# A change to a kernel

A Trainium2 kernel in raw Bass. Each change is traced through the code before it is run; then its result is given, and at the end why.

## The inputs

From the reference program:

~~~python
D_MODEL = 1024
BATCH = 1
SEQ = 256
DEPTH = 2
CHUNK = 64
Q_BLOCK = 128
ROPE_THETA = 500000.0
HEAD_DIM = 64
MLA_HEADS = 8
DIFF_HEADS = 4
FOX_HEADS = 4
D_MIX = (MLA_HEADS + DIFF_HEADS + FOX_HEADS) * HEAD_DIM
MLA_Q_RANK = 384
MLA_KV_RANK = 256
MLA_NOPE = 64
MLA_ROPE = 32
MLA_V = HEAD_DIM
DIFF_QK = HEAD_DIM // 2
DIFF_V = HEAD_DIM
DIFF_ROT = DIFF_QK // 4
DIFF_W = DIFF_HEADS * HEAD_DIM
FOX_W = FOX_HEADS * HEAD_DIM
IN_SPLITS = (MLA_Q_RANK, MLA_KV_RANK, MLA_ROPE,
             DIFF_W, DIFF_W, DIFF_W,
             FOX_W, FOX_W, FOX_W, FOX_HEADS)
IN_COLS = MLA_Q_RANK + MLA_KV_RANK + MLA_ROPE + 3 * DIFF_W + 3 * FOX_W + FOX_HEADS
N_EXPERTS = 16
N_GROUPS = 4
GROUP_SIZE = N_EXPERTS // N_GROUPS
TOP_K = 2
D_EXPERT = 512
DEEPNORM_ALPHA = (2 * DEPTH) ** 0.25
DEEPNORM_BETA = (8 * DEPTH) ** -0.25
LN_EPS = 1e-5
RMS_EPS = 1e-6
NEG_INF = -1e30
F32 = jnp.float32
D_FF = 2816
FFN_RESIDUAL = 0.5
SSD_HEADS = 16
SSD_HEAD_DIM = 64
SSD_GROUPS = 2
WINDOW = 128
def setup_inputs(seed=0):
    out = dict(first_inputs(seed))
    for name, value in second_inputs(seed + 1).items():
        if name != "x":
            out[name + "_2"] = value
    return out
def setup_inputs(seed=0):
    import zlib
    import numpy as np
    out = dict(_drawn_inputs(seed))
    spreads = {}
    factors = {'mla_q_norm_g': 8.0,
     'mla_kv_norm_g': 3.213,
     'diff_lam_k1': 3.323,
     'diff_subln_g': 2.715,
     'mem_norm_2': 7.332,
     'mem_knorm_2': 8.0,
     'ssd_conv_b_2': 3.858,
     'attn_bqkv_2': 4.569,
     'attn_qnorm_2': 7.84,
     'attn_knorm_2': 8.0,
     'attn_sinks_2': 18.825,
     'attn_bo_2': 4.142,
     'xattn_norm_2': 8.0,
     'xattn_qnorm_2': 8.0}
    for name, (base, spread) in spreads.items():
        noise = np.random.default_rng([zlib.crc32(name.encode()), seed]).standard_normal(out[name].shape)
        drawn = base * np.exp(spread * noise) if base else spread * noise
        out[name] = jnp.asarray(drawn.astype(out[name].dtype))
    for name, factor in factors.items():
        out[name] = (out[name] * factor).astype(out[name].dtype)
    return out
~~~

## The kernel

This version passes the check below. Parts that the changes do not touch are left out, as marked.

~~~python
# ... lines 1 to 4 stand in the diff
import concourse.bass as bass
from concourse import mybir
F32 = mybir.dt.float32
F32R = mybir.dt.float32r
I32 = mybir.dt.int32
ACT = mybir.ActivationFunctionType
ALU = mybir.AluOpType
AXX = mybir.AxisListType.X
D, T, DEPTH, HD = 1024, 256, 2, 64
F, NE, FE = 2816, 16, 512
# ... lines 15 to 24 left out
def constants():
    p = np.arange(128)
    out = {}
    out["ident"] = np.eye(128)
    out["zto"] = np.concatenate([np.zeros((128, 128)), (p[:, None] <= p[None, :]) * 1.0, np.ones((128, 128))], axis=1)
# ... lines 30 to 41 left out
def mask_constants():
    c = constants()
    return np.concatenate([c["ident"], c["mchunk"], c["mframe"]], axis=1)
# ... lines 45 to 65 left out
        at, i = 64 * (h % 2) + 32 * (h // 2 % 2), h // 4
# ... lines 67 to 77 left out
    at, out = 0, {}
# ... lines 79 to 100 left out
    at = 0
# ... lines 102 to 155 left out
STREAM += [("mem_wkv", sizes_moving(D, 2 * D)), ("ffn10", [CW] * len(plan_gated(F // 128))),
# ... lines 157 to 165 left out
        at, cols = 0, {}
# ... lines 167 to 196 left out
def pack_small(i):
    f = np.float32
    out = {"const": np.concatenate(list(constants().values()), axis=1).astype(f)}
# ... lines 200 to 232 left out
class Dry:
# ... lines 234 to 237 left out
class Clerk:
# ... lines 239 to 245 left out
    def tick(self, *keys, sem=None, by=1):
        sem = sem or self.name
        self.n[sem] += by
        for key in keys:
            self.K.at[key] = Mark(sem, self.n[sem])
        return self.K.sem[sem], by
# ... lines 252 to 254 left out
    def need(self, *keys):
        out = []
        for key in keys:
            if key is None or self.dry:
                continue
            if isinstance(key, list):
                out += self.need(*key)
                continue
            sem, value = key if isinstance(key, Mark) else self.K.at[key]
            if value > self.seen.get(sem, 0):
                self.seen[sem] = value
                out.append((self.K.sem[sem], value))
        return out
# ... lines 268 to 280 left out
        after = Counter(c.n)
# ... lines 282 to 308 left out
def woven(steps, width):
    going, left = [], list(steps)
    while going or left:
        if len(going) < width and left:
            going.append(left.pop(0))
        for gen in list(going):
# ... lines 315 to 325 left out
    at = 0
# ... lines 327 to 333 left out
def ordered(plan, steps):
    for x in plan:
# ... lines 336 to 338 left out
def placed(plan):
    steps, places = [], []
    for x in plan:
# ... lines 342 to 346 left out
def bc(ap, axis, n):
    ap = ap.unsqueeze(axis)
    shape = list(ap.shape)
    shape[axis] = n
    return ap.broadcast_to(shape)
def r3(ap, b):
    return ap.rearrange("p (a b) -> p a b", b=b)
# ... lines 354 to 359 stand in the diff
        def sb(name, n, dt=F32):
            return ctx.enter_context(nc.sbuf_tensor(name, [128, n], dt))
        self.stage = [sb(f"stage{i}", CW // 2) for i in range(2 * NS)]
        self.hi = [sb(f"hi{i}", CW, F32R) for i in range(NR)]
        self.lo = [sb(f"lo{i}", CW, F32R) for i in range(NR)]
# ... lines 365 to 380 left out
        self.bank = [ctx.enter_context(nc.psum_tensor(f"bank{i}", [128, 512], F32)) for i in range(8)]
# ... lines 382 to 384 left out
        self.at = {}
        self.ident = self.c("ident")
        self.zto = self.c("zto")
        self.tri, self.ones = self.zto[:, 128:256], self.zto[:, 256:384]
# ... lines 389 to 409 left out
    def row(self, stage, name):
# ... lines 411 to 414 left out
    def room(self, at, n, count=None):
        if count is None:
            return self.scr[:, at:at + n]
        return [self.scr[:, at + i * n:at + (i + 1) * n] for i in range(count)]
# ... lines 419 to 421 left out
        name, at, n = self.chunks[i]
# ... lines 423 to 459 left out
    def moving_pe(self, t, c, S, name, Kd, N, ready, free, src=None, turned=False, pairs=PAIRS, wide=512, quarters=False):
# ... lines 461 to 464 left out
        for n0, w, k0, n in plan_moving(Kd, N, wide):
# ... lines 466 to 469 left out
            early = turned and n0 == 0
# ... lines 471 to 509 left out
    def pair_pe(self, t, c, S, name, f, bank, ready, free, turned=False):
        i = c.chunk(name)
        hi, lo = self.hi[i % NR], self.lo[i % NR]
        for x in c.need(("hi", i, 1), ("lo", i, 1), free, None if turned else ready):
# ... lines 514 to 523 left out
        if turned:
# ... lines 525 to 530 left out
        part(1, range(8)).then_inc(*c.tick(("used", i), (S, "prod", f), sem="used"))
    def quad_pe(self, t, c, S, name, f, ready, free):
# ... lines 533 to 546 left out
        m.then_inc(*c.tick(("used", i), *([(S, "prod", f - 1), (S, "prod", f)] if f % 2 else []), sem="used"))
    def turn_pe(self, t, c, S, tag, src, kts, ready, free, b0=4, strip=None):
        strip = strip or (lambda tt, k: src(tt)[:, k * 128:(k + 1) * 128])
        for n, k0 in enumerate(range(0, kts, 2)):
# ... lines 551 to 554 left out
            for j in range(kk):
                for tt in range(2):
                    m = t.transpose(bank[:, j * T + tt * 128:j * T + tt * 128 + 128],
                                    strip(tt, k0 + j), self.ident)
            m.then_inc(*c.tick((S, tag, "tp", n)))
    def turn_act(self, a, c, S, tag, kts, scale=None, free=None, hi=None, b0=4):
# ... lines 561 to 573 left out
    def turn_dve(self, v, c, S, tag, kts, scale=None, free=None, hi=None, lo=None, b0=4):
# ... lines 575 to 592 left out
    def turned(S, tag, kts=8):
        return [(S, tag, "lo", n) for n in range((kts + 1) // 2)]
# ... lines 595 to 608 left out
    def ln_pow(self, g, c, S):
        for tt in range(2):
# ... lines 611 to 613 left out
            g.tensor_tensor(st[:, 15:16], st[:, 14:15], self.c("half")[:, :1], ALU.pow).then_inc(*c.tick((S, "rstd", tt)))
    def ln_scaled(self, v, c, S, src):
        for tt in range(2):
# ... lines 617 to 628 left out
    def ln_turn_pe(self, t, c, S, tag, before, src, free):
        for tt in range(2):
            for n in range(4):
                for w in c.need((before, "scaled", tt), free[n]):
                    t.wait_ge(*w)
                for j in range(2):
                    m = t.transpose(self.bank[4 + n][:, j * T + tt * 128:j * T + tt * 128 + 128],
                                    src[tt][:, (2 * n + j) * 128:(2 * n + j + 1) * 128], self.ident)
                m.then_inc(*c.tick((S, tag, "tp", n)))
    def rms_act(self, a, c, S, tag, src, groups, width, ready, col, junk):
        for i in range(groups):
            for w in c.need(ready, c.last):
                a.wait_ge(*w)
            a.activation(junk[:, :width], src[:, i * width:(i + 1) * width], ACT.Square,
# ... lines 643 to 653 left out
    def rms_x_act(self, a, c, S, src, ready, junk):
        for tt in range(2):
            self.rms_act(a, c, S, ("n", tt), src[tt], 1, D, ready[tt], 64 + 8 * tt, junk)
    def rms_x_dve(self, v, c, S, src, out):
        for tt in range(2):
# ... lines 659 to 664 left out
        for tt in range(2):
            self.rms_pool(g, c, S, ("n", tt), 1, 64 + 8 * tt)
    @staticmethod
    def normed(S):
        return [(S, "xn", 0), (S, "xn", 1)]
    @staticmethod
# ... lines 671 to 673 left out
    def heads_pe(self, t, c, S, tag, src, n, width, ready, banks, free):
        for m, part in enumerate(self.blocks(n)):
# ... lines 676 to 678 left out
            for j, (i, tt) in enumerate(part):
                ins = t.transpose(bank[0:width, j * 128:(j + 1) * 128], src(tt, i), self.ident)
            ins.then_inc(*c.tick((S, tag, "tp", m)))
    def heads_act(self, a, c, S, tag, n, width, dst, banks, p0=0, free=None):
# ... lines 683 to 690 left out
    def heads_dve(self, v, c, S, tag, n, width, dst, banks, p0=0, free=None):
# ... lines 692 to 701 left out
    @staticmethod
# ... lines 703 to 711 left out
    def attention_pe(self, t, c, S, units, ready, free, sc, pt, lean=False, order=None):
        for u, p in order or self.parts(len(units)):
# ... lines 714 to 716 left out
            if p == 0:
                for w in c.need(unit.get("ready", ready), (S, "o" if lean else "exp", u - 2) if u > 1 else free[u]):
# ... lines 719 to 721 left out
                for j in range(H if "scores" in unit else 0):
                    bank = self.bank[PAIRS[u % 2][j // per]]
                    if "mask" in unit and j % per == 0:
                        hb = min(per, H - j)
                        t.matmul(bank[:, :hb * nk], self.identr, bc(unit["mask"], 1, hb), start=True, stop=False)
# ... lines 727 to 729 left out
            elif p == 3:
                for n in range(H * nt // 4):
# ... lines 732 to 734 left out
                    for q in range(4):
                        at = (4 * n + q) * 128
                        m = t.transpose(self.bank[4 + n][:, q * 128:(q + 1) * 128], sc[u % 2][:, at:at + 128], self.ident)
# ... lines 738 to 756 left out
    def attention_dve(self, v, c, S, units, pt, st2=None, lean=False, order=None):
        for u, p in order or self.parts(len(units)):
# ... lines 759 to 803 left out
            elif p == 4:
                hp = 512 // dv
                for i in range((H + hp - 1) // hp):
                    hb = min(hp, H - i * hp)
                    ps = r3(self.bank[PAIRS[u % 2][i] if lean else 6 + (u + i) % 2][:, :hb * dv], dv)
                    rr = bc(s[:, i * hp:i * hp + hb], 2, dv)
# ... lines 810 to 825 left out
    def attention_act(self, a, c, S, units, sc, pt, order=None):
# ... lines 827 to 843 left out
                    a.wait_ge(*w)
                a.activation(pt[u % 2][:, 0:512], self.bank[4][:, :], ACT.Copy).then_inc(*c.tick((S, "pt", u, 0)))
            yield
    def gated_pe(self, t, c, S, name, plan, ready, turned, free4, free0, aside=None, quad=False):
        nf = max(f for k, f in plan if k == "gu") + 1
# ... lines 849 to 860 stand in the diff
                continue
            i = c.chunk(name)
            hi, lo = self.hi[i % NR], self.lo[i % NR]
            for w in c.need(("hi", i, 1), ("lo", i, 1), [(S, "alo", f + j) for j in range(2)],
                            free0 if f == 0 else None):
                t.wait_ge(*w)
            last = f + 2 == nf
            for tt in range(2):
                for j, half in [(j, h) for h in range(2) for j in range(2)] if last else [(j, h) for j in range(2) for h in range(2)]:
                    at = ((f + j) % 4) * T + tt * 128
                    xs = slice(at, at + 128)
                    ws = slice(j * D + half * 512, j * D + half * 512 + 512)
                    out = self.bank[tt * 2 + half][:, :]
                    t.matmul(out, self.ahi[:, xs], hi[:, ws], start=(f + j == 0), stop=False)
                    t.matmul(out, self.ahi[:, xs], lo[:, ws], start=False, stop=False)
                    m = t.matmul(out, self.alo[:, xs], hi[:, ws], start=False, stop=(f + j == nf - 1))
# ... lines 877 to 895 stand in the diff
                a.activation(self.ahi[:, sl], val[f % 4], ACT.Copy).then_inc(*c.tick((S, "ahi", f)))
            if aside:
                aside(f)
    def gated_pool(self, g, c, S, plan, at, gate, aside=None):
        sil = self.room(at, T, 4)
        for kind, f in plan:
            if kind == "gu":
                for w in c.need((S, "sil", f)):
                    g.wait_ge(*w)
# ... lines 905 to 923 stand in the diff
                    *c.tick((S, "alo", f)))
            if aside:
                aside(f)
    def add_dve(self, v, c, S, name, pair_turn, bias=None, split=True):
        turn, n0, w, full = pair_turn
# ... lines 929 to 932 left out
        for tt in range(2):
# ... lines 934 to 945 left out
    @staticmethod
    def xs(S):
        return [(S, "x", 0), (S, "x", 1)]
    def half_squares_act(self, a, c, S, before, junk):
        for tt in range(2):
            for half in range(2):
                col = 64 + 8 * tt + 2 * half
                for w in c.need((before, "y", tt, half), c.last):
                    a.wait_ge(*w)
                a.activation(junk, self.x(tt)[:, half * 512:half * 512 + 512], ACT.Square, scale=1.0 / 32,
# ... lines 956 to 961 left out
    def rstd(self, tt):
        return self.st[:, 65 + 8 * tt:66 + 8 * tt]
    def rms_turn_act(self, a, c, S, before, gain, at):
        self.half_squares_act(a, c, S, before, self.room(at + 2 * D, 512))
        self.turn_act(a, c, S, "n", 8, scale=gain)
    def rms_turn_dve(self, v, c, S, before, gain, at):
        xn = self.room(at, D, 2)
        for tt in range(2):
            self.half_means_dve(v, c, S, tt)
            for w in c.need((S, ("n", tt), "r")):
                v.wait_ge(*w)
            v.tensor_scalar(xn[tt], self.x(tt), self.rstd(tt), None, ALU.mult).then_inc(*c.tick((S, "xn", tt)))
        self.turn_dve(v, c, S, "n", 8, scale=gain)
    def rms_turn_pe(self, t, c, S, at, free):
        xn = self.room(at, D, 2)
        self.turn_rows_pe(t, c, S, "n", xn, self.normed(S), free)
    def turn_rows_pe(self, t, c, S, tag, src, ready, free):
        for tt in range(2):
            for n in range(4):
                for w in c.need(ready[tt], free[n]):
                    t.wait_ge(*w)
                for j in range(2):
                    m = t.transpose(self.bank[4 + n][:, j * T + tt * 128:j * T + tt * 128 + 128],
                                    src[tt][:, (2 * n + j) * 128:(2 * n + j + 1) * 128], self.ident)
                m.then_inc(*c.tick((S, tag, "tp", n)))
    def raw_turn_pe(self, t, c, S, before, free):
        for n in range(4):
            for tt in range(2):
                for w in c.need((before, "y", tt, n // 2), free[n]):
                    t.wait_ge(*w)
                for j in range(2):
                    m = t.transpose(self.bank[4 + n][:, j * T + tt * 128:j * T + tt * 128 + 128],
                                    self.x(tt)[:, (2 * n + j) * 128:(2 * n + j + 1) * 128], self.ident)
            m.then_inc(*c.tick((S, "n", "tp", n)))
    def raw_turn_act(self, a, c, S, before, gain, junk):
        self.turn_act(a, c, S, "n", 8, scale=gain)
        self.half_squares_act(a, c, S, before, junk)
    def raw_turn_dve(self, v, c, S, gain):
        self.turn_dve(v, c, S, "n", 8, scale=gain)
        for tt in range(2):
            self.half_means_dve(v, c, S, tt)
# ... lines 1003 to 1008 left out
        for tt in range(2):
# ... lines 1010 to 1024 left out
        at = q_at + 4096
        proj = self.room(0, IN_COLS, 2)
        R = {"proj": proj, "q": self.room(q_at, 768, 2), "kf": self.room(q_at + 1536, 768, 2),
             "v": self.room(q_at + 3072, 512, 2), "att": self.room(at, 1024, 4),
             "qT": self.room(at + 4096, 8 * T), "kT": self.room(at + 6144, 8 * T),
             "fqT": self.room(at + 8192, 4 * T), "fkT": self.room(at + 9216, 4 * T), "y": self.room(at + 8192, D, 2)}
# ... lines 1031 to 1037 left out
    @staticmethod
    def col(proj, tt, n):
        return proj[tt][:, IN_AT[n]:IN_AT[n] + IN_PARTS[n]]
    def mixer_units(self, l, S):
        R = self.mixer_rooms()
# ... lines 1043 to 1045 left out
        def unit(tt, heads, out, m, kT_, qT_, p0, p1, **kw):
# ... lines 1047 to 1049 left out
            def scores(t, out, h, last):
                fox = kw.get("fox")
# ... lines 1052 to 1064 left out
        for tt, hs in ((0, range(8)), (1, range(4)), (1, range(4, 8))):
            units.append(unit(tt, list(hs), R["o_diff"], 128, kT, qT, 96, 128, scale=32 ** -0.5, lam=self.lam[:, 2:3],
                              ready=[self.heads(S, "dq", 8), self.heads(S, "dk", 8)],
                              v=vals(lambda k: col(k, "dv"), hs[0] // 2, 2)))
        for tt in (0, 1):
            units.append(unit(tt, list(range(4)), R["o_fox"], 384, fkT, fqT, 0, 64, scale=0.125, shift=cum[tt], fox=True,
                              ready=[self.heads(S, "fq", 4), self.heads(S, "fk", 4), (S, "cum"), (S, "lb")],
                              v=vals(lambda k: col(k, "fv"), 0)))
        for tt, hs in ((0, range(8)), (1, range(4)), (1, range(4, 8))):
            units.append(unit(tt, list(hs), R["o_mla"], 128, kT, qT, 0, 96, scale=96 ** -0.5,
# ... lines 1075 to 1084 left out
        for tt in range(2):
            self.rms_act(a, c, S, ("dn", tt), o[tt], 4, 64, (S, "o", 2), 80 + 8 * tt, self.gb_[:, 1088:1152])
    def diff_means_dve(self, v, c, S):
        for tt in range(2):
            self.rms_dve(v, c, S, ("dn", tt), 4, 64, 1e-6, 80 + 8 * tt)
    def diff_pow(self, g, c, S):
        for tt in range(2):
            self.rms_pool(g, c, S, ("dn", tt), 4, 80 + 8 * tt)
    def diff_scaled_dve(self, v, c, l, S, o):
        lam_init = 0.8 - 0.6 * math.exp(-0.3 * l)
        for tt in range(2):
# ... lines 1096 to 1098 left out
            v.tensor_tensor(x, x, bc(self.st[:, col + 4:col + 8], 2, 64), ALU.mult).then_inc(*c.tick())
            for w in c.need(c.last):
                v.wait_ge(*w)
            v.scalar_tensor_tensor(x, x, 1.0 - lam_init, bc(self.row("mla", "subln"), 1, 4),
                                   ALU.mult, ALU.mult).then_inc(*c.tick((S, "dn", tt)))
    def mixer_pe(self, t, c, l):
        S, (before, ln, src) = f"mix{l}", self.before_mixer(l)
        R = self.mixer_rooms()
# ... lines 1107 to 1110 left out
        for w in c.need("const" if l == 0 else joined(before)):
            t.wait_ge(*w)
        self.ln_turn_pe(t, c, S, "x", before, src, [None] * 4)
        x = self.turned(S, "x")
        for i, _ in enumerate(self.moving_pe(t, c, S, wi_a, D, 1024, x, [(None, None)] * 2, turned=True)):
# ... lines 1116 to 1122 left out
        def side():
            yield from self.moving_pe(t, c, S, wi_b, D, 1024, x, [dk[2:4]], pairs=two)
# ... lines 1125 to 1129 left out
            yield from self.moving_pe(t, c, S, wi_c, D, IN_COLS - 2048, x, [self.heads(S, "fk", 4)], pairs=two)
# ... lines 1131 to 1134 left out
            t.matmul(self.bank[6][:, 4:8], self.ones, lf[0], start=True, stop=False)
# ... lines 1136 to 1166 left out
        S, (before, ln, src) = f"mix{l}", self.before_mixer(l)
        R = self.mixer_rooms()
# ... lines 1169 to 1300 left out
        for tt in range(2):
# ... lines 1302 to 1331 left out
    def mixer_dve(self, v, c, l):
        S, (before, ln, src) = f"mix{l}", self.before_mixer(l)
        R = self.mixer_rooms()
        proj, q, kf, vv, qT, kT, y = (R[n] for n in ("proj", "q", "kf", "v", "qT", "kT", "y"))
        col = lambda tt, i: self.col(proj, tt, i)
        row = lambda n: self.row("mla", n)
# ... lines 1338 to 1366 left out
        def scaled(g, n, gain, at):
            for tt in range(2):
# ... lines 1369 to 1371 left out
                v.scalar_tensor_tensor(col(tt, n), col(tt, n), r, row(gain), ALU.mult, ALU.mult).then_inc(
                    *c.tick((S, "lat", g)))
        for i, _ in enumerate(proj_in(wi_a, 1024, 0)):
            if i == 0:
                lam, prod = self.lam, R["att"][3][:, 0:64]
# ... lines 1377 to 1379 left out
                v.tensor_tensor(prod, self.rows[:, a:a + 64], self.rows[:, b:b + 64], ALU.mult).then_inc(*c.tick())
                for w in c.need(c.last):
                    v.wait_ge(*w)
                v.tensor_reduce(lam[:, 0:2], r3(prod, 32), AXX, ALU.add).then_inc(*c.tick((S, "lam0")))
# ... lines 1384 to 1401 left out
        def side():
            lf = [self.st[:, 0:4], self.st[:, 4:8]]
            both, tmp = self.st[:, 0:8], self.st[:, 16:24]
            for i, _ in enumerate(proj_in(wi_b, 1024, 1024)):
                if i == 0:
                    self.ln_x(v, c, before, src, 1, "ln_in" if l == 0 else (before, "ln"))
                if i == 3:
                    for tt in range(2):
                        for w in c.need((S, wi_b, "ev", 1, tt)):
                            v.wait_ge(*w)
                        v.tensor_tensor(lf[tt], col(tt, "ff"), row("fb"), ALU.add).then_inc(*c.tick())
# ... lines 1413 to 1421 left out
            for _ in proj_in(wi_c, IN_COLS - 2048, 2048):
# ... lines 1423 to 1427 left out
                for tt in range(2):
                    v.tensor_scalar(r3(R["lb"][tt], 128), bc(lf[tt], 2, 128), -8.0, None, ALU.mult).then_inc(*c.tick((S, "lb")))
# ... lines 1430 to 1436 left out
            for tt in range(2):
# ... lines 1438 to 1441 left out
                v.tensor_copy(r3(kf[tt], 96)[:, :, 64:96], bc(col(tt, "kr"), 1, 8)).then_inc(*c.tick((S, "kroped")))
# ... lines 1443 to 1502 left out
        S = f"mix{l}"
        R = self.mixer_rooms()
        for i, at in ((0, 64), (1, 72)):
# ... lines 1506 to 1514 left out
        R = {"es": self.room(0, 2048), "xT": self.room(2048, 8 * T), "mm": self.room(4096, D, 2)}
# ... lines 1516 to 1532 left out
    def moe_pe(self, t, c, l):
        S, R = f"moe{l}", self.moe_rooms(l)
# ... lines 1535 to 1537 left out
        for tt in range(2):
# ... lines 1539 to 1549 left out
        t.matmul(bk[:, 8:12], self.ones, grp[:, 4:8], start=False, stop=True).then_inc(*c.tick((S, "places")))
        arms(t, c, self.flag[0:1, 0:1], (S, "flag"), lambda: self.compact_pe(t, c, l), lambda: self.dense_pe(t, c, l), S)
        if l == DEPTH - 1:
            self.turn_pe(t, c, S, "mm", lambda tt: R["mm"][tt], 8, joined(S), [None] * 4)
            for _ in self.moving_pe(t, c, S, "mem_wkv", D, 2 * D, self.turned(S, "mm"), [(joined(S), joined(S))] * 2,
                                    turned=True):
# ... lines 1556 to 1558 left out
        S, R = f"moe{l}", self.moe_rooms(l)
# ... lines 1560 to 1564 left out
        for tt in range(2):
# ... lines 1566 to 1592 left out
        S, R = f"moe{l}", self.moe_rooms(l)
# ... lines 1594 to 1601 left out
    def first_max(self, v, c, mx, out, x, order, n):
# ... lines 1603 to 1607 left out
        v.tensor_tensor(r3(out, n), r3(x, n), bc(mx, 2, n), ALU.is_equal).then_inc(*c.tick())
        for w in c.need(c.last):
            v.wait_ge(*w)
        v.tensor_tensor(r3(out, n), r3(out, n), bc(order, 1, 2), ALU.mult).then_inc(*c.tick())
# ... lines 1612 to 1616 left out
        v.tensor_tensor(r3(out, n), r3(out, n), bc(mx, 2, n), ALU.is_equal).then_inc(*c.tick())
    def moe_dve(self, v, c, l):
        S, R = f"moe{l}", self.moe_rooms(l)
# ... lines 1620 to 1627 left out
        for tt in range(2):
# ... lines 1629 to 1633 left out
        v.tensor_tensor(r3(bi, 16), r3(sc, 16), bc(self.row("moe", "rb"), 1, 2), ALU.add).then_inc(*c.tick())
# ... lines 1635 to 1679 left out
        for tt in range(2):
# ... lines 1681 to 1700 left out
        S, R = f"moe{l}", self.moe_rooms(l)
# ... lines 1702 to 1711 left out
    def gates_dve(self, v, c, V, l):
        S, R = f"moe{l}", self.moe_rooms(l)
# ... lines 1714 to 1718 left out
        v.tensor_tensor(r3(t1, 4), r3(bi, 4), bc(grp, 2, 4), ALU.mult).then_inc(*c.tick())
        for w in c.need(c.last):
            v.wait_ge(*w)
        v.tensor_tensor(r3(t1, 4), r3(t1, 4), bc(t38, 2, 4), ALU.add).then_inc(*c.tick())
# ... lines 1723 to 1741 left out
        v.tensor_tensor(r3(oh, 16), r3(t2, 16), bc(mx, 2, 16), ALU.mult).then_inc(*c.tick((V, "gates")))
    def dense_pe(self, t, c, l):
        S, R = f"moe{l}", self.moe_rooms(l)
# ... lines 1745 to 1747 left out
        for tt in range(2):
# ... lines 1749 to 1761 left out
        S, R = f"moe{l}", self.moe_rooms(l)
# ... lines 1763 to 1769 left out
    def dense_dve(self, v, c, l):
        S, R = f"moe{l}", self.moe_rooms(l)
# ... lines 1772 to 1785 left out
        self.gated_dve(v, c, V, f"exp{l}", plan_experts(), R["dense"], gate=True, quad=True,
                       aside=lambda f: self.mem_norm(v, c, V, l, f))
        for tt in range(2):
# ... lines 1789 to 1798 left out
        S, R = f"moe{l}", self.moe_rooms(l)
# ... lines 1800 to 1804 left out
    def compact_pe(self, t, c, l):
        S, R = f"moe{l}", self.moe_rooms(l)
# ... lines 1807 to 1839 left out
        for kind, f in plan_experts():
# ... lines 1841 to 1862 left out
            for w in c.need(("hi", i, 1), ("lo", i, 1),
                            None if f % 2 else (V, "val", p - 2) if p > 1 else (V, "xlo", 4 + p)):
# ... lines 1865 to 1874 left out
            m.then_inc(*c.tick(("used", i), *([(V, "prod", p)] if f % 2 else []), sem="used"))
            if f == 1:
                for n in range(2):
                    for w in c.need((V, "xlo", 6 + n)):
                        t.wait_ge(*w)
                    for j in range(4):
                        i = (j % 2) * 4 + 2 * n + j // 2
                        m = t.transpose(self.bank[6 + n][:, j * 128:(j + 1) * 128], sel[:, i * 128:(i + 1) * 128].bitcast(F32),
                                        self.ident)
# ... lines 1884 to 1892 left out
    def compact_act(self, a, c, l):
        S, R = f"moe{l}", self.moe_rooms(l)
# ... lines 1895 to 1911 left out
        for kind, f in plan_experts():
# ... lines 1913 to 1920 left out
            if f % 2:
                for w in c.need((V, "prod", p), (V, "val", p - 2) if p > 1 else None):
                    a.wait_ge(*w)
                a.activation(R["sil"][p % 2], self.bank[4 + p % 2][:, 0:T], ACT.Silu).then_inc(*c.tick((V, "sil", p)))
# ... lines 1925 to 1930 left out
    def compact_dve(self, v, c, l):
        S, R = f"moe{l}", self.moe_rooms(l)
# ... lines 1933 to 1968 left out
        for kind, f in plan_experts():
# ... lines 1970 to 1977 left out
            if f % 2:
                for w in c.need((V, "sil", p), (V, "tp", p - 2) if p > 1 else (V, "gc")):
                    v.wait_ge(*w)
                v.scalar_tensor_tensor(R["val"][p % 2], R["sil"][p % 2], R["gc"][:, f // 4:f // 4 + 1],
                                       self.bank[4 + p % 2][:, T:2 * T], ALU.mult, ALU.mult).then_inc(*c.tick((V, "val", p)))
# ... lines 1983 to 1997 left out
        for tt in range(2):
# ... lines 1999 to 2003 left out
    FFN = {"ffn10": ("ffn1_norm0", "moe1"), "ffn20": ("ffn2_norm0", "cross0"),
           "ffn11": ("ffn1_norm1", "ffn20"), "ffn21": ("ffn2_norm1", "cross1")}
    def freed(self, S):
        if S == "moe1":
            return [(S, "mem_wkv", "ev", 2 + b // 2, b % 2) for b in range(4)] + self.turned(S, "mm")
        if S.startswith("ffn"):
            return [(S, "y", b // 2, b % 2) for b in range(4)] + [(S, "val", f) for f in (20, 21, 18, 19)]
        if S == "swa":
            return [(S, "wo_2", "ev", b // 2, b % 2) for b in range(4)] + [(S, "pt", 5, 0), (S, "pt", 5, 1)] + \
                self.turned(S, "o2", 4)
        w = {"cross0": "xwo0", "cross1": "xwo1", "ssd": "out_ssd"}[S]
        return [(S, w, "ev", b // 2, b % 2) for b in range(4)] + self.turned(S, "o")
    def ffn_pe(self, t, c, S):
        gain, before = self.FFN[S]
        free = self.freed(before)
        plan = plan_gated(F // 128)
        if S == "ffn10":
            R = self.moe_rooms(1)
            self.turn_pe(t, c, S, "n", lambda tt: R["xn"][tt], 8, self.normed(S), free[4:])
            def aside(f):
                if f == 3:
                    self.heads_pe(t, c, S, "mk", lambda tt, i: R["mk"][tt][:, i * 128:(i + 1) * 128], 8, 128,
# ... lines 2026 to 2036 stand in the diff
        if S == "ffn10":
            R = self.moe_rooms(1)
            self.turn_act(a, c, S, "n", 8, scale=gain)
            def aside(f):
                if f == 0:
                    for tt in range(2):
                        self.rms_act(a, c, S, ("mk", tt), R["mk"][tt], 4, 256,
                                     [("moe1", "mem_wkv", "ev", n, tt) for n in range(2)], 96 + 32 * tt, self.memk[:, 0:D])
                if f == 3:
# ... lines 2046 to 2053 stand in the diff
        plan = plan_gated(F // 128)
        if S == "ffn10":
            R = self.moe_rooms(1)
            self.turn_dve(v, c, S, "n", 8, scale=gain)
            def aside(f):
                if f == 0:
                    for tt in range(2):
                        self.rms_dve(v, c, S, ("mk", tt), 4, 256, 1e-6, 96 + 32 * tt)
                    for tt in range(2):
                        self.head_scaled(v, c, S, ("mk", tt), R["mk"][tt], 4, 256, self.row("mem", "kn"), 96 + 32 * tt,
                                         "row_mem", (S, "mkn"))
                if f == 3:
# ... lines 2066 to 2073 stand in the diff
                for w in c.need((S, "sum", tt, half)):
                    v.wait_ge(*w)
                v.scalar_tensor_tensor(x, self.bank[tt * 2 + half][:, :], 0.5, x, ALU.mult, ALU.add).then_inc(
                    *c.tick((S, "y", tt, half), (S, "x", tt)))
        c.end(S)
    def ffn_pool(self, g, c, S):
        if S == "ffn10":
# ... lines 2081 to 2085 left out
    def head_scaled(self, v, c, S, tag, x, H, w, gain, col, rows, *done):
# ... lines 2087 to 2089 left out
        v.tensor_tensor(r3(x, w), r3(x, w), bc(r, 2, w), ALU.mult).then_inc(*c.tick())
        for y in c.need(c.last, rows):
            v.wait_ge(*y)
        v.tensor_tensor(r3(x, w), r3(x, w), bc(gain, 1, H), ALU.mult).then_inc(*c.tick(*done))
    def cross_rooms(self):
        return self.room(3 * D, D, 2), self.room(5 * D, 8 * T), self.room(9 * D, D, 2), self.room(11 * D, D, 2)
    @staticmethod
# ... lines 2097 to 2100 left out
    def cross_pe(self, t, c, l):
        S, before, wq, wo = f"cross{l}", ("ssd", "swa")[l], f"xwq{l}", f"xwo{l}"
        q, qT, P, pt = self.cross_rooms()
        free = self.freed(before)
        self.raw_turn_pe(t, c, S, before, free[4:])
        n_lo = self.turned(S, "n")
# ... lines 2107 to 2109 left out
        for i, _ in enumerate(self.moving_pe(t, c, S, wq, D, D, n_lo, [free[0:2], free[2:4]], turned=True)):
# ... lines 2111 to 2113 left out
        for tt in range(2):
# ... lines 2115 to 2123 left out
        for tt in range(2):
            for n in range(2):
                for w in c.need((S, "prob", tt, n), self.heads(S, ("h", tt), 4)):
                    t.wait_ge(*w)
                for x in range(4):
                    m = t.transpose(self.bank[4 + 2 * tt + n][:, x * 128:(x + 1) * 128],
                                    P[tt][:, (4 * n + x) * 128:(4 * n + x + 1) * 128], self.ident)
                m.then_inc(*c.tick((S, "pT", tt, n)))
        for tt in range(2):
# ... lines 2133 to 2141 left out
        for _ in self.moving_pe(t, c, S, wo, D, D, self.turned(S, "o"), [[(S, "exp", 0)] * 2, [(S, "exp", 1)] * 2],
                                turned=True):
            pass
        c.end(S)
    def cross_act(self, a, c, l):
        S, before, wq, wo = f"cross{l}", ("ssd", "swa")[l], f"xwq{l}", f"xwo{l}"
        q, qT, P, pt = self.cross_rooms()
        junk = self.room(2 * D, D)
        self.raw_turn_act(a, c, S, before, f"xattn_norm{l}", junk[:, 0:512])
        def norm(n):
            for tt in range(2):
                self.rms_act(a, c, S, ("q", n, tt), q[tt][:, n * 512:(n + 1) * 512], 2, 256, (S, wq, "ev", n, tt),
                             self.cross_at(n, tt), junk)
# ... lines 2155 to 2160 left out
        for i, (turn, n0, w, full) in enumerate(self.pieces(c, wq, D, D)):
            self.split_act(a, c)
            if full:
                for tt in range(2):
                    for x in c.need((S, wq, "mm", turn, tt), (S, ("n", tt), "r")):
                        a.wait_ge(*x)
                    a.activation(q[tt][:, n0:n0 + w], self.bank[PAIRS[turn % 2][tt]][:, :w], ACT.Copy,
                                 scale=self.rstd(tt)).then_inc(
# ... lines 2169 to 2175 left out
        for tt in range(2):
# ... lines 2177 to 2184 left out
        for tt in range(2):
# ... lines 2186 to 2191 left out
    def cross_dve(self, v, c, l):
        S, before, wq, wo = f"cross{l}", ("ssd", "swa")[l], f"xwq{l}", f"xwo{l}"
        q, qT, P, pt = self.cross_rooms()
        self.raw_turn_dve(v, c, S, f"xattn_norm{l}")
# ... lines 2196 to 2212 left out
        for tt in range(2):
# ... lines 2214 to 2222 left out
        for tt in range(2):
# ... lines 2224 to 2227 left out
            for n in range(2):
# ... lines 2229 to 2231 left out
                v.tensor_tensor(p, p, bc(s[:, 2 * n:2 * n + 2], 2, 256), ALU.mult).then_inc(*c.tick((S, "prob", tt, n)))
        for tt in range(2):
# ... lines 2234 to 2241 left out
        S = f"cross{l}"
# ... lines 2243 to 2247 left out
    def swa_rooms(self):
        R = {"qkv": self.room(0, 1536, 2), "raw": self.room(3072, 1536), "junk": self.room(3072, 64),
# ... lines 2250 to 2252 left out
        at = 6144 + 4096
        R["n"] = at
        R["gain"] = self.room(3072, 64)
# ... lines 2256 to 2260 left out
    def swa_units(self):
        R = self.swa_rooms()
        qkv, o = R["qkv"], R["o"]
        def scores(tt):
            nk = 128 * (tt + 1)
            per = 512 // nk
            def f(t, banks, heads):
                for b in range(2):
                    t.matmul(banks[b][:, :], self.identr, bc(R["window"][:, 256 - nk:256], 1, per), start=True, stop=False)
# ... lines 2270 to 2300 left out
        at, H, col = self.SWA[n]
        return self.swa_rooms()["qkv"][tt][:, at:at + 64 * H], H, col + 32 * tt
    def swa_pe(self, t, c):
        S, before = "swa", "ffn11"
        R = self.swa_rooms()
        qkv, att, o, kd = R["qkv"], R["att"], R["o"], R["kd"]
        free = self.freed(before)
# ... lines 2308 to 2336 left out
    def swa_act(self, a, c):
        S, before = "swa", "ffn11"
        R = self.swa_rooms()
# ... lines 2340 to 2381 left out
    def swa_dve(self, v, c):
        S, before = "swa", "ffn11"
        R = self.swa_rooms()
# ... lines 2385 to 2425 left out
        def scaled(n):
            for tt in range(2):
# ... lines 2428 to 2430 left out
                v.tensor_tensor(r3(x, 64), r3(x, 64), bc(self.st[:, col + H:col + 2 * H], 2, 64), ALU.mult).then_inc(
                    *c.tick((S, "qn", n, tt)))
        def doubled():
            for w in c.need((S, "rows"), (S, "fixed")):
                v.wait_ge(*w)
            v.tensor_tensor(R["gain"], self.row("swa", "qn"), self.row("swa", "kn"), ALU.mult).then_inc(*c.tick())
            for tt in range(2):
# ... lines 2438 to 2441 left out
                v.tensor_tensor(r3(x, 64), r3(x, 64), bc(r, 2, 64), ALU.mult).then_inc(*c.tick())
                for w in c.need(c.last):
                    v.wait_ge(*w)
                v.tensor_tensor(R["kd"][tt].rearrange("p (h s d) -> p h s d", s=2, d=64), bc(r3(x, 64), 2, 2),
                                bc(bc(R["gain"], 1, 2), 1, H), ALU.mult).then_inc(*c.tick((S, "qn", "k", tt)))
# ... lines 2447 to 2476 left out
        S = "swa"
# ... lines 2478 to 2484 left out
        R = {"xr": self.room(0, D, 2), "xd": self.room(2 * D, D), "z": self.room(3 * D, D, 2),
             "cv": self.room(5 * D, 12 * T)}
# ... lines 2487 to 2498 left out
    def ssd_pe(self, t, c):
        S = "ssd"
        R = self.ssd_rooms()
        cv, M = R["cv"], R["u"]
        free = self.freed("ffn10")
# ... lines 2504 to 2545 left out
        def core():
# ... lines 2547 to 2576 left out
            t.matmul(bank[:, 32:48], self.ones, adt[:, 0:16], start=True, stop=True).then_inc(*c.tick((S, "cums")))
# ... lines 2578 to 2626 left out
    def ssd_act(self, a, c):
        S = "ssd"
        R = self.ssd_rooms()
# ... lines 2630 to 2648 left out
        for turn, n0, w, full in self.pieces(c, "ssd_z", D, D + 16, WZ):
# ... lines 2650 to 2652 left out
            if full:
                wz = min(w, D - n0)
                pair = PAIRS[(turn + 1) % 2]
                for tt in range(2):
# ... lines 2657 to 2660 left out
                    a.activation(z[tt][:, n0:n0 + wz], self.bank[pair[tt]][:, :wz], ACT.Silu).then_inc(
# ... lines 2662 to 2671 left out
        a.activation(ea, self.row("ssd", "alog"), ACT.Exp).then_inc(*c.tick((S, "ea")))
# ... lines 2673 to 2761 left out
    def ssd_dve(self, v, c):
        S = "ssd"
        R = self.ssd_rooms()
# ... lines 2765 to 2788 left out
        v.tensor_tensor(r3(both, 16), r3(both, 16), bc(self.row("ssd", "dtb"), 1, 2), ALU.add).then_inc(*c.tick())
# ... lines 2790 to 2823 left out
        def scaled(tt):
# ... lines 2825 to 2827 left out
            v.tensor_tensor(r3(y[tt], 512), r3(y[tt], 512), bc(self.st[:, col + 2:col + 4], 2, 512), ALU.mult).then_inc(
                *c.tick((S, "yn", tt)))
        def core():
# ... lines 2831 to 2833 left out
            v.tensor_tensor(r3(R["cb"], 128), r3(self.bank[5][:, :], 128), bc(self.tri, 1, 4), ALU.mult).then_inc(
                *c.tick((S, "cb")))
            yield
            def ab(tt, hb):
# ... lines 2838 to 2840 left out
                v.tensor_copy(r3(self.gb_[:, hb * 512:(hb + 1) * 512], 128), bc(adt[:, h4], 2, 128)).then_inc(
                    *c.tick((S, "ab", tt, hb)))
            def decayed(tt, hb):
# ... lines 2844 to 2846 left out
                v.tensor_tensor(m3, m3, bc(R["cb"][:, (2 * tt + g) * 128:(2 * tt + g + 1) * 128], 1, 4), ALU.mult).then_inc(
                    *c.tick((S, "M", tt, hb)))
            def summed(tt):
                for g in range(2):
# ... lines 2851 to 2857 left out
                    if tt == 1:
                        for w in c.need((S, "off", "mm", g)):
                            v.wait_ge(*w)
                        v.tensor_tensor(r3(x_, 64), r3(self.bank[6 + g][:, :], 64),
                                        bc(R["dfs"][:, g * 8:g * 8 + 8], 2, 64), ALU.mult).then_inc(*c.tick((S, "off", g)))
# ... lines 2863 to 2876 left out
            v.tensor_tensor(r3(adt, 16), r3(both, 16), bc(ea, 1, 2), ALU.mult).then_inc(*c.tick((S, "adt")))
# ... lines 2878 to 2886 left out
            def steps(tt):
                for w in c.need((S, "xs", 2 * tt), (S, "xs", 2 * tt + 1)):
                    v.wait_ge(*w)
                v.tensor_tensor(r3(xr[tt], 64), r3(xs[tt], 64), bc(dt[tt], 2, 64), ALU.mult).then_inc(*c.tick((S, "xr", tt)))
# ... lines 2891 to 2893 left out
            v.tensor_tensor(r3(R["xd"], 64), r3(xr[0], 64), bc(dte, 2, 64), ALU.mult).then_inc(*c.tick((S, "xd")))
# ... lines 2895 to 2923 left out
        S = "ssd"
# ... lines 2925 to 2996 left out
        for tt in range(2):
# ... lines 2998 to 3036 left out
        for tt in range(2):
# ... lines 3038 to 3081 left out
~~~

## The check

Each version is built for the chip and then run in the instruction-level simulator with its race detector on. The run must end, and the outputs must be finite and agree with the reference within bounds. A version can fail by a data race, a semaphore race, a deadlock, NaN or inf, wrong values, a read of memory that it has not written, or a refusal by the build. The simulator fills memory that was never written with NaN and refuses most reads of bytes that still belong to an earlier tile. The race detector takes semaphore waits and drains, with what follows from them, as order. Queue order serves between TensorE's matmuls and transposes, except in the row-tile case below; on another engine it does not order a compute instruction's write after an earlier compute instruction's read, whatever the distance. It also counts as data races, when nothing orders them, two engines on one PSUM bank and 32-partition quadrant, reads included; two matmuls from different row tiles of one tiling mode into one bank and quadrant; and two Pool instructions in which different Q7 cores both read or both write the same 16 partitions, the cores being counted from each operand's start partition. A wait on an engine's compute instruction covers its earlier compute instructions. Most reads of SBUF or PSUM bytes last written under another tensor's name are refused, padding included.

## Change 1, to the kernel above

~~~diff
--- before.py
+++ after.py
@@ -1,4 +1,5 @@
 from collections import Counter, namedtuple
+from dataclasses import dataclass
 from contextlib import ExitStack
 import math
 import numpy as np
@@ -354,6 +355,14 @@
 def even_odd(ap, w):
     return ap.rearrange("p (s b d) -> p b s d", b=2, d=w)
 PAIRS = [(0, 1), (2, 3)]
+@dataclass
+class Factor:
+    row: object
+    diag: list
+    junk: object
+    strips: list
+    def out(self, f):
+        return self.strips[f % 4]
 class Kernel:
     def __init__(self, nc, ctx, d):
         self.nc, self.d = nc, d
@@ -849,12 +858,12 @@
         for kind, f in plan:
             if kind == "gu" and quad:
                 self.quad_pe(t, c, S, name, f, ready if f == 0 else None,
-                             [(S, "val", f - 4), (S, "val", f - 3)] if f >= 4 else [free4[f, 4 + f], free4[f + 1, 5 + f]]
+                             [(S, "out", f - 4), (S, "out", f - 3)] if f >= 4 else [free4[f, 4 + f], free4[f + 1, 5 + f]]
                              if f % 2 == 0 else None)
                 continue
             if kind == "gu":
                 self.pair_pe(t, c, S, name, f, 4 + f % 4, ready if f == 0 else None,
-                             (S, "val", f - 4) if f >= 4 and (f, 4 + f % 4) not in free4 else free4[f, 4 + f % 4],
+                             (S, "out", f - 4) if f >= 4 and (f, 4 + f % 4) not in free4 else free4[f, 4 + f % 4],
                              turned and f == 0)
                 if aside:
                     aside(f)
@@ -877,19 +886,24 @@
                     if last and j == 1 and (tt, half) != (1, 1):
                         m.then_inc(*c.tick((S, "sum", tt, half)))
             m.then_inc(*c.tick(("used", i), (S, "down", f), (S, "sum", 1, 1), sem="used"))
-    def gated_act(self, a, c, S, name, plan, at, gate=False, aside=None, quad=False):
+    @staticmethod
+    def strips_then(f, quad, factor):
+        if quad:
+            return [f - 1, f] if f % 2 else []
+        return {0: [], 1: [], 2: [0, 1], 3: [2, 3]}.get(f, [f]) if factor else [f]
+    def gated_act(self, a, c, S, name, plan, at, gate=False, aside=None, quad=False, factor=None):
         sil, val = self.room(at, T, 4), self.room(at + 4 * T, T, 4)
         for kind, f in plan:
             c.chunk(name)
             self.split_act(a, c)
             if kind == "d":
                 continue
-            for f in ([f - 1, f] if f % 2 else []) if quad else [f]:
-                bank = self.bank[4 + f % 4]
+            for f in self.strips_then(f, quad, factor):
+                gate_in = factor.out(f)[:, :T] if factor else self.bank[4 + f % 4][:, :T]
                 sl = slice((f % 4) * T, (f % 4 + 1) * T)
-                for w in c.need((S, "prod", f), (S, "val", f - 4) if f >= 4 else None):
+                for w in c.need((S, "out", f) if factor else (S, "prod", f), (S, "val", f - 4) if f >= 4 else None):
                     a.wait_ge(*w)
-                a.activation(sil[f % 4], bank[:, :T], ACT.Silu).then_inc(*c.tick((S, "sil", f)))
+                a.activation(sil[f % 4], gate_in, ACT.Silu).then_inc(*c.tick((S, "sil", f)))
                 for w in c.need((S, "val", f), (S, "down", f - 4 - f % 2) if f >= 4 else None,
                                 (S, "alo", f - 4) if f >= 4 else None):
                     a.wait_ge(*w)
@@ -905,19 +919,30 @@
                 g.tensor_tensor(sil[f % 4], sil[f % 4], gate(f), ALU.mult).then_inc(*c.tick((S, "gate", f)))
                 if aside:
                     aside(f)
-    def gated_dve(self, v, c, S, name, plan, at, gate=False, aside=None, quad=False):
+    def gated_dve(self, v, c, S, name, plan, at, gate=False, aside=None, quad=False, factor=None):
         sil, val = self.room(at, T, 4), self.room(at + 4 * T, T, 4)
         for kind, f in plan:
             c.chunk(name)
             self.split_dve(v, c)
             if kind == "d":
                 continue
-            for f in ([f - 1, f] if f % 2 else []) if quad else [f]:
-                bank = self.bank[4 + f % 4]
+            for f in self.strips_then(f, quad, factor):
+                up = self.bank[4 + f % 4][:, T:]
                 sl = slice((f % 4) * T, (f % 4 + 1) * T)
+                if factor:
+                    if f == 0:
+                        for w in c.need((S, "across")):
+                            v.wait_ge(*w)
+                        v.tensor_copy(factor.row, self.bank[0][:, :T]).then_inc(*c.tick((S, "row")))
+                    for w in c.need((S, "prod", f), (S, "row"), (S, "sil", f - 4) if f >= 4 else None):
+                        v.wait_ge(*w)
+                    v.tensor_tensor(r3(factor.out(f), T), r3(self.bank[4 + f % 4][:, :], T), bc(factor.row, 1, 2),
+                                    ALU.mult).then_inc(*c.tick((S, "out", f)))
+                    up = factor.out(f)[:, T:]
                 for w in c.need((S, "gate" if gate else "sil", f), (S, "ahi", f - 4) if f >= 4 else None):
                     v.wait_ge(*w)
-                v.tensor_tensor(val[f % 4], sil[f % 4], bank[:, T:], ALU.mult).then_inc(*c.tick((S, "val", f)))
+                v.tensor_tensor(val[f % 4], sil[f % 4], up, ALU.mult).then_inc(
+                    *c.tick((S, "val", f), *(() if factor else ((S, "out", f),))))
                 for w in c.need((S, "ahi", f), (S, "down", f - 4 - f % 2) if f >= 4 else None, c.last):
                     v.wait_ge(*w)
                 v.tensor_tensor(self.alo[:, sl], val[f % 4], self.ahi[:, sl].bitcast(F32), ALU.subtract).then_inc(
@@ -2026,11 +2051,22 @@
                                   (S, "mkn"), (4, 5, 6, 7), [(S, "val", f) for f in range(4)])
             free4 = {(4 + m, 4 + m): (S, "mk", "ev", m) for m in range(4)}
         else:
-            self.rms_turn_pe(t, c, S, 0, free[4:])
-            aside, free4 = None, {}
+            R = self.factor()
+            self.raw_turn_pe(t, c, S, before, free[4:])
+            def aside(f):
+                if f == 1:
+                    for tt in range(2):
+                        for w in c.need((S, "diag", tt), free[0]):
+                            t.wait_ge(*w)
+                        m = t.matmul(self.bank[0][:, tt * 128:(tt + 1) * 128], self.ones, R.diag[tt], start=True, stop=True)
+                    m.then_inc(*c.tick((S, "across")))
+            free4 = {}
+            free = [free[0:4] + [(S, "row")]] + free[1:]
         free4.update({(f, 4 + f): (S, "n", "lo", f) for f in range(4)})
         self.gated_pe(t, c, S, S, plan, self.turned(S, "n"), True, free4, free[0:4], aside)
         c.end(S)
+    def factor(self):
+        return Factor(self.room(0, T), self.room(T, 128, 2), self.room(2 * T, 512), self.room(1024, 2 * T, 4))
     def ffn_act(self, a, c, S):
         gain, before = self.FFN[S]
         plan = plan_gated(F // 128)
@@ -2046,8 +2082,9 @@
                     self.heads_act(a, c, S, "mk", 8, 128, self.memk, (4, 5, 6, 7))
             self.gated_act(a, c, S, S, plan, R["ffn"], aside=aside)
         else:
-            self.rms_turn_act(a, c, S, before, gain, 0)
-            self.gated_act(a, c, S, S, plan, 3 * D)
+            R = self.factor()
+            self.raw_turn_act(a, c, S, before, gain, R.junk)
+            self.gated_act(a, c, S, S, plan, 3 * D, factor=R)
         c.end(S)
     def ffn_dve(self, v, c, S):
         gain, before = self.FFN[S]
@@ -2066,8 +2103,13 @@
                     self.heads_dve(v, c, S, "mk", 8, 128, self.memk, (4, 5, 6, 7))
             self.gated_dve(v, c, S, S, plan, R["ffn"], aside=aside)
         else:
-            self.rms_turn_dve(v, c, S, before, gain, 0)
-            self.gated_dve(v, c, S, S, plan, 3 * D)
+            R = self.factor()
+            self.raw_turn_dve(v, c, S, gain)
+            for tt in range(2):
+                for w in c.need((S, ("n", tt), "r")):
+                    v.wait_ge(*w)
+                v.tensor_scalar(R.diag[tt], self.ident, self.rstd(tt), None, ALU.mult).then_inc(*c.tick((S, "diag", tt)))
+            self.gated_dve(v, c, S, S, plan, 3 * D, factor=R)
         for tt in range(2):
             for half in range(2):
                 x = self.x(tt)[:, half * 512:half * 512 + 512]
~~~

### Trace

1. The diff in order.
- Header: imports `dataclass` and adds `Factor` (row, diag, junk, strips, and `out(f)` giving `strips[f % 4]`).
- `gated_pe`: bank-free keys change from `(S, "val", f - 4)` to `(S, "out", f - 4)`, for banks 4 to 7.
- `strips_then` and `gated_act`: with a factor, strips are delayed and the Silu input is `factor.out(f)[:, :T]`.
- `gated_dve`: with a factor, it copies bank 0 columns 0:256 to `factor.row`, writes `factor.out(f)` (512 columns) and takes `up` from there. Without one, `(S, "out", f)` is ticked with `val`.
- `ffn_pe`: `raw_turn_pe`, an `aside` that multiplies `ones` by `diag` into bank 0, and a rebinding of `free`.
- `factor()`: scratch 0:256 row, 256:512 diag, 512:1024 junk, 1024:3072 strips.
- `ffn_act`, `ffn_dve`: raw turn, diag production, and `factor=R`.

2. Do non-factor users of the gated routines still find their keys? `quad_pe` and `pair_pe` now need `(S, "out", f - 4)`. The tick becomes `*c.tick((S, "val", f), *(() if factor else ((S, "out", f),)))`, so for `ffn10` and the dense experts "out" carries the same mark as "val". The wait has the same value, and this closes.

3. Is `strips_then` complete with a factor? Trip f=0 gives [], f=1 gives [], f=2 gives [0, 1], f=3 gives [2, 3], f=4 gives [4], f=21 gives [21]. Strips 0 to 21 each appear once (F // 128 = 22). For f=4, PE needs `(S, "out", 0)`, produced after the DVE's split for f=2, which does not wait on product 4. No cycle comes from the delay itself.

4. Scratch extents: T = 256, so row is 0:256, diag two blocks in 256:512, junk 512:1024, strips four blocks of 512 in 1024:3072. `sil` starts at 3·1024 = 3072 and `val` at 4096. No two overlap.

5. Strip reuse at f=4: the DVE overwrites `out(0)` after `(S, "sil", 0)`, which covers ACT's read. Its own read of `up` for strip 0 is the `val` operation, and a DVE wait for `(S, "ahi", 0)` follows at strip 0. ACT issues `ahi` after waiting on `(S, "val", 0)`, so that read is covered. The read of `out(f)` after its own write waits on `(S, "sil", f)`, and ACT waited on `(S, "out", f)` before that, so it is covered too.

6. Operands: the DVE scaling takes one PSUM input (bank) and one SBUF input (`row`), within the one-PSUM-input limit. The bank view is 2 by 256, and `bc(factor.row, 1, 2)` matches it. `R.diag[tt]` is 128 by 128, F32, against F32 `self.ones`. Ones times diag(rstd) gives rstd of token n in every partition, which is the wanted row. The two matmuls write disjoint columns 0:128 and 128:256 of bank 0 with `start=True`. The second clears the bank's bits, but nothing accumulates onto the first, so the data stays.

7. Now the `aside` in `ffn_pe`, taken for `ffn20`, `ffn11` and `ffn21`:
`for w in c.need((S, "diag", tt), free[0]): t.wait_ge(*w)`.
When is `free[0]` evaluated? `aside` is a nested function and `free` is a local of `ffn_pe`, so Python reads the binding at the time of the call. After the definition comes
`free = [free[0:4] + [(S, "row")]] + free[1:]`.
`gated_pe` is called after that line, and it calls `aside(f)` after each `pair_pe`. At the call for f=1, `free[0]` is therefore the list of the four old keys plus `(S, "row")`, not the single old key of bank 0.

8. Does `need` expand that list? `if isinstance(key, list): out += self.need(*key)` does, so PE gets a wait for the mark of `(S, "row")` at tt=0, unless `seen` already covers it. Who ticks it? Only the DVE:
`v.tensor_copy(factor.row, self.bank[0][:, :T]).then_inc(*c.tick((S, "row")))`.
Just before it stands `for w in c.need((S, "across")): v.wait_ge(*w)`. `(S, "across")` is ticked by `m.then_inc(*c.tick((S, "across")))`, on the matmul that PE issues after the wait.

9. Can `seen` on PE drop the wait? The row copy is emitted on the DVE at plan entry f=2, inside strip 0, after that entry's `split_dve`. By `aside(1)` the PE has waited on the low halves of chunks f=0 and f=1, on `(S, "n", "lo", 0)` and `(S, "n", "lo", 1)`, and next on `(S, "diag", tt)`. The raw turn and diag stand before `gated_dve`. The chunk splits that PE needs by f=1 are emitted no later than the f=2 split, before the row copy. None has a mark as high as the row's, so `value > self.seen.get(sem, 0)` holds and the wait is emitted. `Dry` and the `self.dry` branch show that marks are collected beforehand, which is needed anyway for keys such as `(S, "diag", tt)` of another engine; the body of that pass is left out.

10. The cycle in `ffn20`: PE waits for the DVE count of the row copy before issuing the across matmul. The DVE, in order, waits for the PE count of the across matmul before the row copy. Neither waiting queue passes its own wait. ACT then stops at `(S, "out", 0)`. This does not depend on timing.

11. Does the other use of the rebound list close? `free0 if f == 0` gives the first down projection `(S, "row")` among its waits, so banks 0 to 3 are not overwritten before the row is read. That use is sound; only the late read inside `aside` is not.

12. Could something fail before `ffn20` reaches this point? `raw_turn_pe` waits on `(before, "y", tt, n // 2)` and `free[4 + n]`. `raw_turn_act` puts squares in junk, waiting on `(before, "y", tt, half)` and `c.last`. Diag waits for `(S, ("n", tt), "r")`, after the squares and means. The old path wrote scratch 0:2048 behind the same `y` keys. Some late users of that scratch in `cross0` are left out, but nothing printed shows an unordered access there.

13. Weighing: the riskier-looking pieces (strip reuse, bank 0 against the down sums, key renaming) close. The late-bound `free[0]` puts `(S, "row")` in front of its own producer's input, on every schedule, in the first FFN with a factor. The forecast is a deadlock between PE and DVE.

Verdict before the run: it deadlocks (chance of passing: 3 in 100).

### Result

The version deadlocked.

~~~text
DeadlockException: Deadlock detected!
simulate(): machine quiescent with 32 timeline(s) still parked — deadlock:
  core 0 I-18896: parked on SemWait { wait: SyncWait { sync_type: semaphore, id: 102, ant_name: Some("s_dve"), wait_mode: sem_ge_imm, wait_value: Some(1037), wait_reg: None }, receive_overhead_ns: 29 }
  core 0 I-1937: parked on SemWait { wait: SyncWait { sync_type: semaphore, id: 104, ant_name: Some("s_hi"), wait_mode: sem_ge_imm, wait_value: Some(611), wait_reg: None }, receive_overhead_ns: 0 }
  core 0 I-30228: parked on SemWait { wait: SyncWait { sync_type: semaphore, id: 100, ant_name: Some("s_pe"), wait_mode: sem_ge_imm, wait_value: Some(391), wait_reg: None }, receive_overhead_ns: 7 }
  core 0 I-35800: parked on SemWait { wait: SyncWait { sync_type: semaphore, id: 102, ant_name: Some("s_dve"), wait_mode: sem_ge_imm, wait_value: Some(1038), wait_reg: None }, receive_overhead_ns: 8 }
[cut]
~~~

## Trying a fix

Steps 7 to 10 found it. Likely, s_dve 1037 is PE's wait for (S, "row"), s_pe 391 the DVE's for (S, "across"), and adjacent s_dve 1038 ACT's for (S, "out", 0); s_hi 611 follows. The list is cut. Bank 0's old key must be bound before the rebinding.

~~~diff
--- before.py
+++ after.py
@@ -2053,9 +2053,10 @@
         else:
             R = self.factor()
+            bank0_free = free[0]
             self.raw_turn_pe(t, c, S, before, free[4:])
             def aside(f):
                 if f == 1:
                     for tt in range(2):
-                        for w in c.need((S, "diag", tt), free[0]):
+                        for w in c.need((S, "diag", tt), bank0_free):
                             t.wait_ge(*w)
                         m = t.matmul(self.bank[0][:, tt * 128:(tt + 1) * 128], self.ones, R.diag[tt], start=True, stop=True)
~~~

The across matmuls now wait only for the diagonals and the previous phase's use of bank 0, so across, row and out(0) follow in order. The first down projection still waits for the row through the rebound list. The patch adds no space and no tick. The remaining risk is a second fault hidden behind the deadlock: scratch 0:3072 is used in a new way beside left-out loads of the next phases, and the rounding changes. A pass is likelier than not. Chance of passing: 77 in 100.

The patched version passed the check.

The pass confirms that the late read of `free[0]` was all that the check refused, and that the scratch and rounding risks named in the forecast do not show in the simulator; the patched version was not run on a chip. The patch cures the fault and gives up no part of the change: `aside` keeps its wait on bank 0's old key, and the first down projection keeps `(S, "row")`. The one branch serves `ffn20`, `ffn11` and `ffn21`.

## Why change 1 failed

Two rules decide it: Python reads a closure variable when the nested function is called, and each engine's waits stand in front of its later instructions. Before the change this branch set `aside` to `None` and never rebound `free`, so no key of the FFN's own product stood in that list. A chip would hang too: the Trainium skill's page on debugging hangs lists unsatisfiable semaphore waits as a cause.

The trace in hindsight. The forecast was right. Step 7 decided it by asking when `free[0]` is read; steps 8 to 10 closed the cycle. Recounted: 2816 / 128 = 22 strips, 0 to 21, each once; scratch 0:256, 256:512, 512:1024, 1024:3072, with `sil` from 3072. The deadlock, gone once `aside` reads the old key, bears out step 9's answer that `seen` does not drop the wait. Step 3 rests on the unprinted plan order, step 9 on the unprinted body of the dry pass, and step 12 on unprinted users of the scratch. The patched version passes with the same strips and bank-0 use, which supports steps 3 to 6, 11 and 12 in the simulator only.

To carry over. When a change rebinds a variable that a nested function above it reads, evaluate that function with the value at its call. Then check that a key added to protect a result from overwriting has not become a wait in front of the instruction that produces the result's input.
